# Reordered steps, operand sums and operand preparation for the two seven-product block multiplications at the end of the block

A Trainium2 kernel in Tile, reviewed for correctness before it was run.

## The reference

~~~python
import jax, jax.numpy as jnp
from jax import lax
import numpy as np
D_MODEL = 1024
BATCH = 1
SEQ = 1024
DEPTH = 1
GRID_W = 64
CTX_LEN = 256
CONV_WIDTH = D_MODEL
CONV_KERNEL = 31
N_HEADS = 16
N_KV_HEADS = 4
HEAD_DIM = 64
GROUP = N_HEADS // N_KV_HEADS
ATTN_WIDTH = N_HEADS * HEAD_DIM
KV_WIDTH = N_KV_HEADS * HEAD_DIM
Q_BLOCK = 128
ROPE_THETA = 10000.0
ROPE_AXIS_DIM = HEAD_DIM // 2
EPS = 1e-6
ATTN_SCALE = HEAD_DIM ** -0.5
IN_SPLITS = (2 * CONV_WIDTH, CONV_WIDTH, ATTN_WIDTH, KV_WIDTH, KV_WIDTH, ATTN_WIDTH, 2 * D_MODEL)
IN_WIDTH = sum(IN_SPLITS)
IN_OFFSETS = tuple(int(o) for o in np.cumsum(IN_SPLITS)[:-1])
kernel_name = "hybrid_conformer_gqa_prefix_dit_block"
def rms_norm(x, g):
    xf = x.astype(jnp.float32)
    y = xf * lax.rsqrt(jnp.mean(xf * xf, axis=-1, keepdims=True) + EPS)
    return (y * g.astype(jnp.float32)).astype(x.dtype)
def layer_norm(x, g, b):
    xf = x.astype(jnp.float32)
    mu = jnp.mean(xf, axis=-1, keepdims=True)
    var = jnp.mean(jnp.square(xf - mu), axis=-1, keepdims=True)
    y = (xf - mu) * lax.rsqrt(var + EPS)
    return (y * g.astype(jnp.float32) + b.astype(jnp.float32)).astype(x.dtype)
def axial_rope_tables(n_tokens):
    rows = n_tokens // GRID_W
    row = jnp.repeat(jnp.arange(rows, dtype=jnp.float32), GRID_W)
    col = jnp.tile(jnp.arange(GRID_W, dtype=jnp.float32), rows)
    inv_freq = ROPE_THETA ** (-jnp.arange(0, ROPE_AXIS_DIM, 2, dtype=jnp.float32) / ROPE_AXIS_DIM)
    ang = jnp.concatenate([row[:, None] * inv_freq, col[:, None] * inv_freq], axis=-1)
    return jnp.cos(ang), jnp.sin(ang)
def apply_rope(x, cos, sin):
    cos = cos.astype(x.dtype)[None, :, None, :]
    sin = sin.astype(x.dtype)[None, :, None, :]
    x1, x2 = jnp.split(x, 2, axis=-1)
    return jnp.concatenate([x1 * cos - x2 * sin, x2 * cos + x1 * sin], axis=-1)
def gqa_attend(qblk, k_all, v_all):
    s = jnp.einsum('bqkgd,bskd->bkgqs', qblk, k_all).astype(jnp.float32) * ATTN_SCALE
    p = jax.nn.softmax(s, axis=-1).astype(v_all.dtype)
    return jnp.einsum('bkgqs,bskd->bqkgd', p, v_all)
def latent_attention(q, k_all, v_all):
    b, n = q.shape[0], q.shape[1]
    nblk = n // Q_BLOCK
    qb = q.reshape(b, nblk, Q_BLOCK, N_KV_HEADS, GROUP, HEAD_DIM).transpose(1, 0, 2, 3, 4, 5)
    o = lax.map(lambda qblk: gqa_attend(qblk, k_all, v_all), qb)
    return o.transpose(1, 0, 2, 3, 4, 5).reshape(b, n, ATTN_WIDTH)
def conv_module(u, gate, conv_w, conv_b, ln_g, ln_b, w_conv_out):
    a, g = jnp.split(u, 2, axis=-1)
    y = a * jax.nn.sigmoid(g)
    pad = CONV_KERNEL // 2
    y = lax.conv_general_dilated(
        y, conv_w[:, None, :], window_strides=(1,), padding=[(pad, pad)],
        dimension_numbers=('NWC', 'WIO', 'NWC'), feature_group_count=CONV_WIDTH) + conv_b
    y = jax.nn.silu(layer_norm(y, ln_g, ln_b))
    y = y * jax.nn.silu(gate)
    return y @ w_conv_out
def split_proj(p):
    return jnp.split(p, IN_OFFSETS, axis=-1)
def merge_branches(y_conv, y_attn, gm, w_out):
    ga, gb = jnp.split(gm, 2, axis=-1)
    return (jax.nn.sigmoid(ga) * y_conv + jax.nn.sigmoid(gb) * y_attn) @ w_out
def setup_inputs(seed: int = 0) -> dict:
    key = jax.random.key(seed)
    ks = jax.random.split(key, 20)
    f32 = jnp.float32
    def nrm(k, shape, scale):
        return jax.random.normal(k, shape, f32) * scale
    L, D = DEPTH, D_MODEL
    return {
        "x": nrm(ks[0], (BATCH, SEQ, D), 1.0),
        "c": nrm(ks[1], (BATCH, D), 1.0),
        "ctx": nrm(ks[2], (BATCH, CTX_LEN, D), 1.0),
        "c_ctx": nrm(ks[3], (D,), 1.0),
        "w_mod": nrm(ks[4], (L, D, 3 * D), 0.5 * D ** -0.5),
        "b_mod": nrm(ks[5], (L, 3 * D), 0.02),
        "g_pre": 1.0 + nrm(ks[6], (L, D), 0.02),
        "g_post": 1.0 + nrm(ks[7], (L, D), 0.02),
        "w_in": nrm(ks[8], (L, D, IN_WIDTH), D ** -0.5),
        "conv_w": nrm(ks[9], (L, CONV_KERNEL, CONV_WIDTH), CONV_KERNEL ** -0.5),
        "conv_b": nrm(ks[10], (L, CONV_WIDTH), 0.02),
        "ln_g": 1.0 + nrm(ks[11], (L, CONV_WIDTH), 0.02),
        "ln_b": nrm(ks[12], (L, CONV_WIDTH), 0.02),
        "w_conv_out": nrm(ks[13], (L, CONV_WIDTH, D), CONV_WIDTH ** -0.5),
        "q_norm_g": 1.0 + nrm(ks[14], (L, HEAD_DIM), 0.02),
        "k_norm_g": 1.0 + nrm(ks[15], (L, HEAD_DIM), 0.02),
        "w_attn_out": nrm(ks[16], (L, ATTN_WIDTH, D), ATTN_WIDTH ** -0.5),
        "w_out": nrm(ks[17], (L, D, D), D ** -0.5),
    }
def reference(x, c, ctx, c_ctx, w_mod, b_mod, g_pre, g_post, w_in, conv_w, conv_b,
              ln_g, ln_b, w_conv_out, q_norm_g, k_norm_g, w_attn_out, w_out):
    b, n, _ = x.shape
    cos, sin = axial_rope_tables(n)
    for l in range(DEPTH):
        last = l == DEPTH - 1
        sh, sc, gt = jnp.split(jax.nn.silu(c) @ w_mod[l] + b_mod[l], 3, axis=-1)
        shc, scc, gtc = jnp.split(jax.nn.silu(c_ctx) @ w_mod[l] + b_mod[l], 3, axis=-1)
        h = rms_norm(x, g_pre[l]) * (1.0 + sc[:, None, :]) + sh[:, None, :]
        hc = rms_norm(ctx, g_pre[l]) * (1.0 + scc) + shc
        ua, gate_a, q, k, v, gate_b, gm = split_proj(h @ w_in[l])
        ua_c, gate_a_c, q_c, k_c, v_c, gate_b_c, gm_c = split_proj(hc @ w_in[l])
        q = apply_rope(rms_norm(q.reshape(b, n, N_HEADS, HEAD_DIM), q_norm_g[l]), cos, sin)
        k = apply_rope(rms_norm(k.reshape(b, n, N_KV_HEADS, HEAD_DIM), k_norm_g[l]), cos, sin)
        v = v.reshape(b, n, N_KV_HEADS, HEAD_DIM)
        k_c = rms_norm(k_c.reshape(b, CTX_LEN, N_KV_HEADS, HEAD_DIM), k_norm_g[l])
        v_c = v_c.reshape(b, CTX_LEN, N_KV_HEADS, HEAD_DIM)
        k_all = jnp.concatenate([k, k_c], axis=1)
        v_all = jnp.concatenate([v, v_c], axis=1)
        o = latent_attention(q, k_all, v_all)
        y_attn = (o * jax.nn.silu(gate_b)) @ w_attn_out[l]
        y_conv = conv_module(ua, gate_a, conv_w[l], conv_b[l], ln_g[l], ln_b[l], w_conv_out[l])
        out = merge_branches(y_conv, y_attn, gm, w_out[l])
        x_new = x + gt[:, None, :] * rms_norm(out, g_post[l])
        if not last:
            q_c = rms_norm(q_c.reshape(b, CTX_LEN, N_KV_HEADS, GROUP, HEAD_DIM), q_norm_g[l])
            o_c = gqa_attend(q_c, k_c, v_c).reshape(b, CTX_LEN, ATTN_WIDTH)
            y_attn_c = (o_c * jax.nn.silu(gate_b_c)) @ w_attn_out[l]
            y_conv_c = conv_module(ua_c, gate_a_c, conv_w[l], conv_b[l], ln_g[l], ln_b[l], w_conv_out[l])
            out_c = merge_branches(y_conv_c, y_attn_c, gm_c, w_out[l])
            ctx = ctx + gtc * rms_norm(out_c, g_post[l])
        x = x_new
    return x
_drawn_inputs = setup_inputs
def setup_inputs(seed=0):
    import zlib
    import numpy as np
    out = dict(_drawn_inputs(seed))
    spreads = {}
    factors = {'ctx': 5.832,
     'g_pre': 6.549,
     'g_post': 25.922,
     'conv_b': 21.974,
     'ln_g': 38.173,
     'ln_b': 38.435,
     'q_norm_g': 8.0,
     'k_norm_g': 8.0}
    for name, (base, spread) in spreads.items():
        noise = np.random.default_rng([zlib.crc32(name.encode()), seed]).standard_normal(out[name].shape)
        drawn = base * np.exp(spread * noise) if base else spread * noise
        out[name] = __import__('jax').numpy.asarray(drawn.astype(out[name].dtype))
    for name, factor in factors.items():
        out[name] = (out[name] * factor).astype(out[name].dtype)
    return out
~~~

## The kernel before

This version passed the check below.

Parts that the change does not touch are left out, as marked.

~~~python
from contextlib import ExitStack
import numpy as np
import concourse.bass as bass
import concourse.tile as tile
from concourse import mybir
from concourse.masks import make_identity
from concourse._compat import with_exitstack
F32 = mybir.dt.float32
F32R = mybir.dt.float32r
AF = mybir.ActivationFunctionType
ALU = mybir.AluOpType
AX = mybir.AxisListType
PSUM = bass.MemoryType.PSUM
DRAM = bass.MemoryType.DRAM
P = 128
D = 1024
T = 1024
CT = 256
KD = 8
NT = 8
HD = 64
NH = 16
NG = 4
TAPS = 31
PAD = 15
EPS = 1e-6
SCALE = HD ** -0.5
NKC = (T + CT) // P
@with_exitstack
def block_kernel(ctx: ExitStack, tc: tile.TileContext, x, cx, cc, wmod, bmodT, bmodg, vecs, gpost,
                 wkv, wq, wch, wco, wao, wout, convw, qg, kg, rcos, rsin, out):
    nc = tc.nc
    SP = nc.sync
# ... lines 34 to 42 left out
    PE, V, S, G = (Ordered(e) for e in (nc.tensor, nc.vector, nc.scalar, nc.gpsimd))
    const = ctx.enter_context(tc.tile_pool(name="const", bufs=1))
    dram = ctx.enter_context(tc.tile_pool(name="scratch", bufs=1, space=DRAM))
    sb = ctx.enter_context(tc.tile_pool(name="sb", bufs=1))
# ... lines 47 to 51 left out
    def tl(tag, shape, bufs, dtype=F32, pool="sb"):
        return pools[pool].tile(list(shape), dtype, tag=tag, bufs=bufs, name=nm(tag))
    def opened(name, side="left"):
        p = tc.tile_pool(name=nm(name), bufs=1, side=side, reuse_waits="tile")
# ... lines 56 to 60 left out
    def share(bufs):
        p = tc.tile_pool(name=nm("share"), bufs=1, space=PSUM, reuse_waits="tile")
# ... lines 63 to 66 left out
    def pt(tag, shape=(P, 512), dtype=F32):
        for _, pool, bufs in shares:
            if tag in bufs:
                return pool.tile(list(shape), dtype, tag=tag, bufs=bufs[tag], name=nm("p" + tag))
    share({"pj": 2})
    share({"m": 2, "o": 2})
    share({"s": 2})
    def halves(n, tag="t2", pool="sb"):
        t = [[[tl(tag, (P, 512), 32, F32R, pool) for _ in range(2)] for _ in range(n)] for _ in range(2)]
        return [[[t[hf][k][i] for hf in range(2)] for i in range(2)] for k in range(n)]
    def f32(ap):
        return ap.bitcast(F32)
    def split(hi, lo, src, he=None, le=None):
        if he is V or he is G:
            he.tensor_copy(hi, src)
# ... lines 82 to 90 left out
    ident = const.tile([P, P], F32, name="ident")
    make_identity(nc, ident)
    ones = const.tile([P, P], F32, name="ones")
    V.memset(ones[:], 1.0)
    mhalf = const.tile([P, 20], F32, name="mhalf")
    V.memset(mhalf[:], -0.5)
    cT = const.tile([P, KD, 2], F32, name="cT")
    SP.dma_start(out=cT[:], in_=cc)
    vec = const.tile([P, 4, KD], F32, name="vec")
    cvb, lng, lnb, gpre = (vec[:, i, :] for i in range(4))
    bmT = const.tile([P, 16], F32, name="bmT")
    cw = const.tile([P, KD, TAPS], F32, name="cw")
    lngh = const.tile([P, KD], F32, name="lngh")
    lnbh = const.tile([P, KD], F32, name="lnbh")
    gq = const.tile([P, 2, HD], F32, name="gq")
# ... lines 106 to 175 left out
    sc = const.tile([P, KD, 2], F32, name="sc")
# ... lines 177 to 179 left out
    ss = const.tile([P, 10], F32, name="ss")
    rs = const.tile([P, 10], F32, name="rs")
# ... lines 182 to 193 left out
    modc = const.tile([P, 2, KD, 2], F32, name="modc")
    colA = const.tile([P, KD, 2], F32, name="colA")
# ... lines 196 to 217 left out
    def mod_cols(q, rows):
# ... lines 219 to 225 left out
        for part in range(2):
            V.tensor_tensor(out=modc[:, part, ks, :], in0=pc[:, :, 64 + 32 * part:66 + 32 * part],
                            in1=modc[:, part, ks, :], op=ALU.add)
        V.scalar_tensor_tensor(out=colA[:, ks, :], in0=modc[:, 1, ks, :], scalar=1.0,
                               in1=gpre[:, ks].unsqueeze(2).to_broadcast([P, 2, 2]), op0=ALU.add, op1=ALU.mult)
    def transposed(k, tag):
        hf = int(tag == "m")
# ... lines 233 to 236 left out
    def staged(k):
        p = transposed(k, ("s", "o", "pj")[k % 3])
        (S.copy if k % 2 else V.tensor_copy)(st0[k][:], p[:])
    def modulated(k, hf):
        if hf:
            hT[k][1].append(tl("t2", (P, 512), 32, F32R))
        hi, lo = hT[k][0][hf], hT[k][1][hf]
        src = transposed(k, "m")[:] if hf else st0[k][:]
        h = tl("ts", (P, 512), 4)
        S.activation(h[:], src, AF.Identity, scale=colA[:, k, 0:1], bias=modc[:, 0, k, 0:1])
        split(hi[:], lo[:], h[:], S if k % 2 else V)
    cH = [(tl("ch", (P, 4, 256), 4, F32R, "st"), tl("ch", (P, 4, 256), 4, F32R, "st")) for _ in range(2)]
    def modulated_ctx(half):
        for k2 in range(2):
# ... lines 251 to 260 left out
            yield 1
            split(cH[half][0][:, ks, :], cH[half][1][:, ks, :], h[:], V)
            yield 2
    FIRST = (8, 0, 16)
    w0 = [([], []) for _ in FIRST]
    raw0 = {}
    def first_load(j, half):
        raw0[j, half] = tl("wraw", (P, 4, P), 3, pool="st")
        SP.dma_start(out=raw0[j, half][:], in_=wch[FIRST[j]][:, 4 * half:4 * half + 4, :])
    def first_split(j, half, le=G):
        if j < 2:
            hi, lo = tl("whi", (P, 4, P), 4, F32R)[:], tl("wlo", (P, 4, P), 4, F32R)[:]
        else:
            t = tl("y4", (P, 8, P), 3, F32R)
            hi, lo = t[:, 0:4, :], t[:, 4:8, :]
        split(hi, lo, raw0[j, half][:], le=le)
        w0[j][0].append(hi)
        w0[j][1].append(lo)
    p0 = {}
    def first_jobs(js, ks, hf):
# ... lines 281 to 287 left out
    AB, C, ABC = (0, 1), (2,), (0, 1, 2)
# ... lines 289 to 376 left out
    def rope_tables():
        tcos, tsin = tl("blk", (P, NT, 32), 4, pool="A"), tl("blk", (P, NT, 32), 4, pool="A")
        SP.dma_start(out=tcos[:], in_=rcos)
        SP.dma_start(out=tsin[:], in_=rsin)
        yield 6
        for i in range(2):
            CC = tl("rope", (P, NT, HD), 4, pool="A")
            SS = tl("rope", (P, NT, HD), 4, pool="A")
            for hh in range(2):
                a, b = hh * 32, (1 - hh) * 32
                V.tensor_tensor(out=CC[:, :, a:a + 32], in0=tcos[:, :, 0:32],
                                in1=gq[:, i, a:a + 32].unsqueeze(1).to_broadcast([P, NT, 32]), op=ALU.mult)
                V.scalar_tensor_tensor(out=SS[:, :, a:a + 32], in0=tsin[:, :, 0:32], scalar=(1.0 if hh else -1.0),
                                       in1=gq[:, i, b:b + 32].unsqueeze(1).to_broadcast([P, NT, 32]),
                                       op0=ALU.mult, op1=ALU.mult)
                yield 2
            rope.append((CC, SS))
    khiD = [dram.tile([HD, T + CT], F32, name=nm("khiD")) for _ in range(NG)]
    kloD = [dram.tile([HD + 1, T + CT], F32, name=nm("kloD")) for _ in range(NG)]
    vD = [dram.tile([P, NKC, HD], F32, name=nm("vD")) for _ in range(NG)]
    r1D = [dram.tile([P, T], F32, name=nm("r1D")) for _ in range(NH)]
    accD = [dram.tile([P, T], F32, name=nm("accD")) for _ in range(KD)]
    gaD = [dram.tile([P, T], F32, name=nm("gaD")) for _ in range(KD)]
    tgaD = [dram.tile([P, T], F32, name=nm("tgaD")) for _ in range(KD)]
    tgbD = [dram.tile([P, T], F32, name=nm("tgbD")) for _ in range(KD)]
    ogD = [dram.tile([P, T], F32, name=nm("ogD")) for _ in range(KD)]
    gbD = [dram.tile([P, T], F32, name=nm("gbD")) for _ in range(KD)]
    mcD = [dram.tile([P, T], F32, name=nm("mcD")) for _ in range(KD)]
    recD = [dram.tile([1024], F32, name=nm("recD")) for _ in range(NH)]
    gtD = dram.tile([2, 512], F32, name="gtD")
    opD = [[[dram.tile([P, 2, 512], F32, name=nm("opD")) for _ in range(4)] for _ in range(8)] for _ in range(2)]
    def kv_piece(src, vst, i):
        S.copy(vst[:, i, :], src)
    def kstage(src, c0, g, pool):
        hi, lo = tl("kst", (HD, 256), 8, F32R, pool), tl("kst", (HD, 256), 8, F32R, pool)
        S.copy(hi[:], src)
        V.tensor_tensor(out=lo[:], in0=src, in1=f32(hi[:]), op=ALU.subtract)
        SP.dma_start(out=khiD[g][:, c0:c0 + 256], in_=f32(hi[:]))
        SP.dma_start(out=kloD[g][0:HD, c0:c0 + 256], in_=f32(lo[:]))
    def head_rstd(sq, n, pool):
        st = tl("stat", (P, n), 4, pool=pool)
        V.tensor_reduce(out=st[:], in_=sq, axis=AX.X, op=ALU.add)
        V.tensor_scalar(out=st[:], in0=st[:], scalar1=1.0 / HD, scalar2=EPS, op0=ALU.mult, op1=ALU.add)
        r = tl("stat", (P, n), 4, pool=pool)
        G.tensor_tensor(out=r[:], in0=st[:], in1=mhalf[:, :n], op=ALU.pow)
        return r
    def ones_rows():
        for g in range(NG):
            SP.dma_start(out=kloD[g][HD:HD + 1, :].rearrange("o (a b) -> (o a) b", b=P), in_=ones[0:NKC, :])
    def ctx_kv():
        whi, wlo, raws = [], [], []
        for k in range(0, KD, 2):
            raws.append(tl("x4", (P, 2, 512), 10, pool="st"))
            SP.dma_start(out=raws[-1][:], in_=wkv[:, k:k + 2, :])
        yield 0
        for raw in raws:
            hi, lo = tl("x4", (P, 2, 512), 10, F32R, "st"), tl("x4", (P, 2, 512), 10, F32R, "st")
            split(hi[:], lo[:], raw[:])
            whi += [hi[:, 0, :], hi[:, 1, :]]
            wlo += [lo[:, 0, :], lo[:, 1, :]]
# ... lines 437 to 439 left out
        for m in range(2):
# ... lines 441 to 444 left out
            for g in range(NG):
                kv_piece(p[:, g, 1, :], vst[g], m)
            S.copy(kc[:, m, :, :], p[:, :, 0, :])
            yield 1
        for g in range(NG):
# ... lines 450 to 467 left out
    def group_w(g):
        gw[g] = [], []
        raws = []
        def load(k):
            raws.append(tl("wgr", (P, 2, 384), 4, pool="wg"))
            SP.dma_start(out=raws[-1][:, :, 0:128], in_=wkv[:, k:k + 2, g * 128:(g + 1) * 128])
            SP.dma_start(out=raws[-1][:, :, 128:384], in_=wq[g, :, k:k + 2, :])
        for k in range(0, KD, 2):
            load(k)
        yield 6
        for k in range(0, KD, 2):
            hi, lo = tl("wgh", (P, 2, 384), 4, F32R, "wg"), tl("wgl", (P, 2, 384), 4, F32R, "wg")
            split(hi[:], lo[:], raws[k // 2][:], le=G)
            for i in range(2):
                gw[g][0].append(hi[:, i, :])
                gw[g][1].append(lo[:, i, :])
            yield 2 if g else 4
    SUB, ADD = ALU.subtract, ALU.add
    LEFT = ((1, 0, None), (2, 1, None), (4, 3, None), (5, 3, (2, ADD, 3)), (7, 2, (0, SUB, 2)), (6, 0, (3, SUB, 0)),
            (3, 1, (1, SUB, 0)))
    RIGHT = ((1, 0, None), (2, 2, None), (3, 3, None), (5, 0, (1, SUB, 0)), (7, 1, (3, SUB, 1)), (6, 3, (3, SUB, 0)),
             (4, 2, (2, SUB, 3)))
    RAW = {(0, 2): lambda t: wao[t][:, 4:8, :].rearrange("p k c -> p (k c)"),
           (1, 1): lambda t: wout[t * P:(t + 1) * P, 0:512],
           (1, 2): lambda t: wout[(t + 4) * P:(t + 5) * P, 0:512],
           (1, 3): lambda t: wout[(t + 4) * P:(t + 5) * P, 512:1024]}
    def operands():
        for side in range(2):
            for t in range(4):
                for u in range(2):
                    b = [tl("blk", (P, 256), 4, pool="A") for _ in range(4)]
                    for i in range(4):
                        r, c = divmod(i, 2)
                        if side == 0:
                            src = wao[t + 4 * r][:, 4 * c + 2 * u:4 * c + 2 * u + 2, :]
                            SP.dma_start(out=b[i][:].rearrange("p (k c) -> p k c", c=P), in_=src)
                        else:
                            c0 = c * 512 + u * 256
                            SP.dma_start(out=b[i][:], in_=wout[(t + 4 * r) * P:(t + 4 * r + 1) * P, c0:c0 + 256])
                    yield 4
                    for n, i, f in (LEFT, RIGHT)[side]:
                        if f:
                            G.tensor_tensor(out=b[i][:], in0=b[f[0]][:], in1=b[f[2]][:], op=f[1])
                        if (side, n) in RAW:
                            continue
                        w = tl("opw", (P, 2, 256), 2, F32R, "A")
                        split(w[:, 0, :], w[:, 1, :], b[i][:], G, G)
                        yield 2
                        SP.dma_start(out=opD[side][n][t][:, :, u * 256:u * 256 + 256], in_=f32(w[:]))
    R1 = {}
    def qkv_mm(g, q):
        whi, wlo = gw[g]
        vst = tl("vst", (P, 2, HD), 3, F32, "A")
        st = tl("stat", (P, 10), 4, pool="A")
        pp = []
        for i in range(2):
            m = q * 2 + i
            p = pt("o", (P, 6, HD))
            for k in range(KD):
                hi, lo = (hT[k][j][m // 4][:, m % 4 * P:(m % 4 + 1) * P] for j in range(2))
                mm3(p[:].rearrange("p a c -> p (a c)"), hi, lo, whi[k], wlo[k], k == 0, k == KD - 1)
            yield
            with urgent():
                kv_piece(p[:, 1, :], vst, i)
            for j in range(5):
                junk = tl("sq", (P, HD), 2, pool="A")
                S.activation(junk[:], p[:, j + (j > 0), :], AF.Square, accum_out=st[:, 5 * i + j:5 * i + j + 1])
            pp.append(p)
            yield
        SP.dma_start(out=vD[g][:, q * 2:q * 2 + 2, :], in_=vst[:])
        V.tensor_scalar(out=st[:], in0=st[:], scalar1=1.0 / HD, scalar2=EPS, op0=ALU.mult, op1=ALU.add)
        r = tl("stat", (P, 10), 4, pool="A")
        G.tensor_tensor(out=r[:], in0=st[:], in1=mhalf[:, :10], op=ALU.pow)
# ... lines 541 to 548 left out
    def qkv_rope(g, q, zt):
        z, tmp = zt
        ms = slice(q * 2, q * 2 + 2)
        for (a, b, tab) in ((0, 1, 1), (1, 5, 0)):
            CC, SS = rope[tab]
            n = b - a
            for hh in range(2):
                l, h = hh * 32, (1 - hh) * 32
                V.tensor_tensor(out=tmp[:, :, a:b, l:l + 32], in0=z[:, :, a:b, h:h + 32],
                                in1=SS[:, ms, l:l + 32].unsqueeze(2).to_broadcast([P, 2, n, 32]), op=ALU.mult)
            V.tensor_tensor(out=z[:, :, a:b, :], in0=z[:, :, a:b, :],
                            in1=CC[:, ms, :].unsqueeze(2).to_broadcast([P, 2, n, HD]), op=ALU.mult)
        V.tensor_tensor(out=z[:], in0=z[:], in1=tmp[:], op=ALU.add)
    def qkv_tr(g, q, ztr):
        z = ztr[0]
# ... lines 564 to 576 left out
        for e in range(2):
            R = R1[g, q // 2, e]
            src = p[e * HD:(e + 1) * HD, :, :]
            S.copy(R[0:HD, :, c0:c0 + 256], src)
            V.tensor_tensor(out=R[HD:P, :, c0:c0 + 256], in0=src, in1=f32(R[0:HD, :, c0:c0 + 256]), op=ALU.subtract)
            if q % 2:
# ... lines 583 to 585 left out
    taps = []
    tap_ins = [None]
    def pump(n):
        for _ in range(min(n, len(taps))):
            taps.pop(0)()
    def conv_jobs(j):
        st = {}
        def gate(w, hf):
            if hf == 0:
                st["y"] = tl("y4", (P, T), 3)
            st[hf] = tl("ts", (P, 512), 4)
            yield from proj(w, hT, hf, lambda p, tok: S.activation(st[hf][:], p[:], AF.Tanh, scale=0.5))
        def value(w, hf):
            yield from proj(w, hT, hf, lambda p, tok: V.scalar_tensor_tensor(
                out=st["y"][:, tok], in0=st[hf][:], scalar=1.0, in1=p[:], op0=ALU.add, op1=ALU.mult))
            if hf:
                conv_taps(j, st["y"])
        return [(wch[8 + j], gate), (wch[j], value)]
    def conv_first():
        y = tl("y4", (P, T), 3)
        for hf in range(2):
            tok = slice(hf * 512, hf * 512 + 512)
            t = tl("ts", (P, 512), 4)
            S.activation(t[:], p0[0, hf][:], AF.Tanh, scale=0.5)
            V.scalar_tensor_tensor(out=y[:, tok], in0=t[:], scalar=1.0, in1=p0[1, hf][:], op0=ALU.add, op1=ALU.mult)
        conv_taps(0, y)
    in_psum = [True, 0]
    def conv_taps(j, y):
        st = {}
        def first():
            if j == 0 or not in_psum[0]:
                st["acc"] = tl("acc", (P, T), 2)
            else:
                if j == 1:
                    unshare(1)
# ... lines 621 to 624 left out
        def tap(i):
            o = i - PAD
            a, b = max(0, -o), min(T, T - o)
            acc = st["acc"]
            to = acc
            if in_psum[1] == j and (i == TAPS - 1 or not in_psum[0]):
                st["acc"] = to = tl("acc", (P, T), 2)
                for c, d in ((0, a), (b, T)):
                    if c < d:
                        S.copy(to[:, c:d], acc[:, c:d])
                in_psum[1] = 0
            tap_ins[0] = V.scalar_tensor_tensor(out=to[:, a:b], in0=y[:, a + o:b + o], scalar=cw[:, j, i:i + 1],
                                                in1=acc[:, a:b], op0=ALU.mult, op1=ALU.add)
        def last():
            acc = st["acc"]
            if j == 0:
                G.tensor_copy(ysum[:], acc[:])
            else:
                G.tensor_tensor(out=ysum[:], in0=ysum[:], in1=acc[:], op=ALU.add)
            SP.dma_start(out=accD[j][:], in_=acc[:])
        taps.append(first)
        for i in range(TAPS):
            if i != PAD:
                taps.append(lambda i=i: tap(i))
        q = taps.pop()
        taps.append(lambda: (q(), last()))
    def tanh_job(src, dst):
        def ev(p, tok):
            t = tl("ts", (P, 512), 4)
            S.activation(t[:], p[:], AF.Tanh, scale=0.5)
            SP.dma_start(out=dst[:, tok], in_=t[:])
        return src, lambda w, hf: proj(w, hT, hf, ev)
    def silu_out(p, dst):
        t = tl("ts", (P, 512), 4)
        S.activation(t[:], p[:], AF.Tanh, scale=0.5)
        V.scalar_tensor_tensor(out=t[:], in0=t[:], scalar=1.0, in1=p[:], op0=ALU.add, op1=ALU.mult)
        SP.dma_start(out=dst, in_=t[:])
    def silu_job(src, dst):
        return src, lambda w, hf: proj(w, hT, hf, lambda p, tok: silu_out(p, dst[:, tok]))
    NW = NH
    NS = NW * NKC
    BATCH = 5
    LEAD = 8
# ... lines 668 to 764 left out
    def pair_end(w):
# ... lines 766 to 772 left out
        O = tl("O", (P, 512), 1, pool="B")
        V.tensor_tensor(out=O[:], in0=sgs.pop(w)[:], in1=acc_o.pop(w)[:], op=ALU.mult)
        dn = tl("og", (P, 2, P), 2, pool="B")
        S.copy(dn[:], p[:])
        dc = tl("dc", (P, 8), 2, pool="B")
        SP.dma_start(out=dc[:], in_=dn[0:P:32, :, :])
# ... lines 779 to 789 left out
    HALVES = (slice(0, 512), slice(512, T))
    def ln_rows(src, bias):
# ... lines 792 to 794 left out
        c = tl("lnc", (P, NT), 3, pool="B")
        V.tensor_scalar(out=c[:], in0=p[:, :, 0], scalar1=1.0 / D, scalar2=bias, op0=ALU.mult, op1=ALU.add)
        return c
    def ln_spread(c):
        d = tl("acc", (P, T), 2)
        for hf in range(2):
            p = pt("m")
            for m in range(4):
                PE.transpose(p[:, m * P:(m + 1) * P], c[:, hf * 4 + m:hf * 4 + m + 1].to_broadcast([P, P]), ident[:])
            S.copy(d[:, hf * 512:(hf + 1) * 512], p[:])
        return d
    def ln_mean():
# ... lines 807 to 812 left out
    def ln_var():
# ... lines 814 to 820 left out
        for j in range(KD):
# ... lines 822 to 828 left out
            if j == 0:
                S.activation(sq[:], a[j][:], AF.Square)
            else:
                b = tl("y4", (P, T), 3)
                S.activation(b[:], a[j][:], AF.Square)
                G.tensor_tensor(out=sq[:], in0=sq[:], in1=b[:], op=ALU.add)
            yield 2
        yield 6
# ... lines 837 to 843 left out
    def z_prep():
# ... lines 845 to 849 left out
        for j in range(KD):
# ... lines 851 to 864 left out
            for tok in HALVES:
                V.scalar_tensor_tensor(out=a[j][:, tok], in0=th[:, tok], scalar=1.0, in1=a[j][:, tok], op0=ALU.add,
                                       op1=ALU.mult)
                yield 1
# ... lines 869 to 872 left out
    def z_split(hf):
# ... lines 874 to 883 left out
        for j in range(KD):
            if j + 2 < KD:
                load(j + 2)
            split(zt[j][0][hf][:], zt[j][1][hf][:], a[j][:])
            yield 1 + j % 2
    GP = []
    def last_split():
        yield from z_split(1)
        GP.append(tl("ysum", (P, T), 1))
        yield 1
        yield from post_gate(GP[0])
    def conv_out_job(j):
        def ev(p, tok):
            t = tl("ts", (P, 512), 4)
            SP.dma_start(out=t[:], in_=tgaD[j][:, tok])
            V.scalar_tensor_tensor(out=t[:], in0=t[:], scalar=1.0, in1=p[:], op0=ALU.add, op1=ALU.mult)
            SP.dma_start(out=mcD[j][:, tok], in_=t[:])
        return wco[j], lambda w, hf: proj(w, zt, hf, ev)
    def post_gate(GP):
        rows = tl("acc", (P, T), 2)
        for k in range(0, KD, 2):
            w = []
            for i in range(2):
                w.append(tl("y4", (P, T), 3))
                SP.dma_start(out=w[i][:], in_=wmod[(k + i) * P:(k + i + 1) * P, 2 * D:3 * D])
            yield 5
# ... lines 910 to 915 left out
            for i in range(2):
                for hf in range(2):
                    c = 64 * i + 32 * hf
                    r = rows[32 * hf:32 * hf + 1, 0:512]
                    if k + i:
                        V.tensor_tensor(out=r, in0=r, in1=p[c:c + 1, :], op=ALU.add)
                    else:
                        S.copy(r, p[c:c + 1, :])
        yield 2
        for hf in range(2):
            SP.dma_start(out=gtD[hf:hf + 1, :], in_=rows[32 * hf:32 * hf + 1, 0:512])
        SP.dma_start(out=GP[:], in_=gtD[:].rearrange("a b -> (a b)").partition_broadcast(P))
        b = [tl("y4", (P, T), 3) for _ in range(2)]
        SP.dma_start(out=b[0][:], in_=bmodg.partition_broadcast(P))
        SP.dma_start(out=b[1][:], in_=gpost.partition_broadcast(P))
        yield 8
        V.tensor_tensor(out=GP[:], in0=GP[:], in1=b[0][:], op=ALU.add)
        yield 2
        V.scalar_tensor_tensor(out=GP[:], in0=GP[:], scalar=0.125, in1=b[1][:], op0=ALU.mult, op1=ALU.mult)
    STEPS = [(0, n) for n in (1, 5, 2, 7, 6, 3, 4)] + [(1, n) for n in (1, 7, 6, 5, 4, 3, 2)]
    XB, YB = ("s", "s", "pj", "pj"), ("m", "m", "o", "o")
    O4 = []
    M4 = [[None] * 4 for _ in range(4)]
    data, coef, tmp, gates = {}, {}, {}, {}
    def heads_load():
        O4.extend([[tl("O4", (P, 512), 16, pool="C") for _ in range(4)] for _ in range(4)])
        for b in range(4):
            if b == 3:
                yield
            r, c = divmod(b, 2)
            for t in range(4):
                SP.dma_start(out=O4[b][t][:], in_=ogD[t + 4 * r][:, c * 512:c * 512 + 512])
    def coef_load(i):
        side, n = STEPS[i]
        coef[i] = []
        for t in range(4):
            if i % 2:
                hi, lo = tl("whi", (P, 512), 4, F32R), tl("wlo", (P, 512), 4, F32R)
            else:
                hi, lo = tl("W", (P, 512), 8, F32R, "C"), tl("W", (P, 512), 8, F32R, "C")
            if (side, n) in RAW:
                raw = tl("t2", (P, 512), 32)
                SP.dma_start(out=raw[:], in_=RAW[side, n](t))
                split(hi[:], lo[:], raw[:], le=G)
            else:
                for j, w in enumerate((hi, lo)):
                    SP.dma_start(out=f32(w[:]), in_=opD[side][n][t][:, j, :])
            coef[i].append((hi, lo))
    DATA = [(0, None), (0, (1, SUB, 0)), (2, None), (1, (3, SUB, 1)), (0, (3, SUB, 0)), (3, None), (2, (2, SUB, 0)),
            (0, None), (0, (0, SUB, 1)), (0, (3, SUB, 0)), (1, (1, ADD, 3)), (3, None), (0, (2, SUB, 0)), (2, None)]
    def data_split(i):
        blk = M4 if STEPS[i][0] else O4
        b, f = DATA[i]
        data[i] = []
        for t in range(4):
            if f:
                G.tensor_tensor(out=blk[b][t][:], in0=blk[f[0]][t][:], in1=blk[f[2]][t][:], op=f[1])
            hi, lo = tl("opd", (P, 512), 16, F32R, "C"), tl("opd", (P, 512), 16, F32R, "C")
            split(hi[:], lo[:], blk[b][t][:])
            data[i].append((hi, lo))
    def merge_load(b, t):
        r, c = divmod(b, 2)
        y = gates[b, t] = tl("acc", (P, 2, 512), 2) if t == 3 else tl("y4", (P, 2, 512), 3)
        tok = slice(c * 512, c * 512 + 512)
        SP.dma_start(out=y[:, 0, :], in_=tgbD[t + 4 * r][:, tok])
        SP.dma_start(out=y[:, 1, :], in_=mcD[t + 4 * r][:, tok])
    def merge(b, t, src, add):
        m = M4[b][t] = tl("t2", (P, 512), 32)
        y = gates.pop((b, t))
        (G if b == 3 else V).tensor_tensor(out=m[:], in0=src, in1=add, op=ADD)
        V.scalar_tensor_tensor(out=m[:], in0=y[:, 0, :], scalar=1.0, in1=m[:], op0=ADD, op1=ALU.mult)
        V.scalar_tensor_tensor(out=m[:], in0=m[:], scalar=2.0, in1=y[:, 1, :], op0=ALU.mult, op1=ADD)
    qs = {}
    ys = {}
    xr = {}
    def rows_load(m):
        xr[m] = tl("acc", (P, T), 2) if m % 4 == 3 else tl("y4", (P, T), 3)
        SP.dma_start(out=xr[m][:], in_=x[m * P:(m + 1) * P, :])
    def finish(b, t, src, add, GP):
        r, c = divmod(b, 2)
        m = t + 4 * r
        d = slice(c * 512, c * 512 + 512)
        last = m in qs
        if not last:
            qs[m] = tl("q", (P, 4), 8, pool="C")
        q = qs[m]
        y = ys[m, c] = tl("t2", (P, 512), 32)
        V.tensor_tensor(out=y[:], in0=src, in1=add, op=ADD)
        junk = tl("junk", (P, 512), 1, pool="C")
        S.activation(junk[:], y[:], AF.Square, accum_out=q[:, last:last + 1])
        if not last:
            V.tensor_scalar(out=q[:, 2:3], in0=q[:, 0:1], scalar1=1.0 / (64 * D), scalar2=EPS, op0=ALU.mult, op1=ADD)
        else:
            V.scalar_tensor_tensor(out=q[:, 2:3], in0=q[:, 1:2], scalar=1.0 / (64 * D), in1=q[:, 2:3],
                                   op0=ALU.mult, op1=ADD)
            G.tensor_tensor(out=q[:, 3:4], in0=q[:, 2:3], in1=mhalf[:, 0:1], op=ALU.pow)
        V.tensor_tensor(out=y[:], in0=y[:], in1=GP[:, d], op=ALU.mult)
        if last:
            for h in (1 - c, c):
                y, d = ys[m, h], slice(h * 512, h * 512 + 512)
                V.scalar_tensor_tensor(out=y[:], in0=y[:], scalar=q[:, 3:4], in1=xr[m][:, d], op0=ALU.mult, op1=ADD)
                (S if r else SP).dma_start(out=out[m * P:(m + 1) * P, d], in_=y[:])
    def block_step(i, GP):
        side, n = STEPS[i]
        for t in range(4):
            p = pt((XB, YB)[i % 2][t])
            for k in range(4):
                if side == 0:
                    (whi, wlo), (mhi, mlo) = [[w[:, k * P:k * P + P] for w in coef[i][t]], [d[:] for d in data[i][k]]]
                else:
                    (whi, wlo), (mhi, mlo) = [[d[:, t * P:t * P + P] for d in data[i][k]], [w[:] for w in coef[i][k]]]
                mm3(p[:], whi, wlo, mhi, mlo, k == 0, k == 3)
            e = lambda j: tmp[side, j, t][:]
            if n in (1, 5, 7):
                g = tmp[side, n, t] = tl("O4", (P, 512), 16, pool="C") if side else tl("t2", (P, 512), 32)
                S.copy(g[:], p[:])
            if n == 6:
                u = e(1)
                if side:
                    tmp[side, 0, t] = tl("O4", (P, 512), 16, pool="C")
                    u = e(0)
                V.tensor_tensor(out=u, in0=p[:], in1=e(1), op=ADD)
                if side:
                    G.tensor_tensor(out=e(7), in0=u, in1=e(7), op=ADD)
                else:
                    G.tensor_tensor(out=e(5), in0=u, in1=e(5), op=ADD)
                    merge(3, t, e(5), e(7))
                    G.tensor_tensor(out=e(7), in0=u, in1=e(7), op=ADD)
            if side == 0:
                if n in (2, 3, 4):
                    merge({2: 0, 3: 1, 4: 2}[n], t, p[:], e({2: 1, 3: 5, 4: 7}[n]))
            elif n == 5:
                finish(3, t, p[:], e(7), GP)
                G.tensor_tensor(out=e(0), in0=e(0), in1=e(5), op=ADD)
            elif n in (2, 3, 4):
                finish({2: 0, 3: 1, 4: 2}[n], t, p[:], e({2: 1, 3: 0, 4: 7}[n]), GP)
    gate_jobs = [silu_job(wch[16 + j], gaD[j]) for j in range(1, KD)]
    gate_jobs += [silu_job(wch[24 + j], gbD[j]) for j in range(KD)]
    tanh_jobs = [tanh_job(wch[32 + j], tgaD[j]) for j in range(KD)]
    tanh_jobs += [tanh_job(wch[40 + j], tgbD[j]) for j in range(KD)]
    early = gate_jobs[0:2]
    for j in range(1, KD):
        early += conv_jobs(j)
        for _ in range(2 - j % 2):
            early.append(gate_jobs[len(early) - 2 * j])
    early += gate_jobs[len(early) - 2 * (KD - 1):] + tanh_jobs
    zjobs = [conv_out_job(j) for j in range(KD)]
    NF = 16 * len(early)
    nj = len(early)
    fill = stream(early + zjobs, (nj - 2, nj, nj + KD - 2))
    next(fill)
# ... lines 1067 to 1074 left out
    NB = 12 * 16 + 48
# ... lines 1076 to 1087 left out
    RATE = 0.25
# ... lines 1089 to 1091 left out
    RATE = 0.45
    for d in ck:
        work(d)
    RATE = 0.2
# ... lines 1096 to 1101 left out
    for d in group_w(0):
        work(d)
    prev = None
    per = (NF - done[0] - NB - 72) // 16
    ops = operands()
    rest = 0
    for g in range(NG):
        for q in range(4):
            mm = qkv_mm(g, q)
            next(mm)
            if prev:
                qkv_rope(*prev)
            else:
                pump(3)
            next(mm)
            next(mm)
            pump(3)
            next(mm)
            due = 0 if q == 3 else 1 if (g, q) == (0, 0) else -1
            if q == 2 and g < NG - 1:
                bg = group_w(g + 1)
                next(bg)
            for i in range(per):
# ... lines 1125 to 1127 left out
                if g + q:
                    if rest == 0:
                        rest = next(ops, -1)
                    rest -= 1
                if i == 2 and prev:
                    qkv_tr(*prev)
                if i == 4:
# ... lines 1135 to 1137 left out
                if i == due:
                    d = next(bg, None)
                    due = i + d if d else -1
            if q in (0, 3):
                run(bg)
# ... lines 1143 to 1146 left out
    RATE = 0.5
# ... lines 1148 to 1185 left out
    def later(step, gen):
        late.setdefault(step, []).append(gen)
    def one(f):
        f()
# ... lines 1190 to 1201 left out
    for i in range(2 * NS):
        n, e = divmod(i, 2)
        w, c = divmod(n, NKC)
        at = i % (2 * NKC)
        if w % 4 == 2 and at == 0 and w + 2 < NW:
            load_group(w // 4 + 1)
        if at == 18 - LEAD and w + 2 < NW:
            max_load(w + 2, 0)
            max_load(w + 2, 1)
        if at == 18 and w + 2 < NW:
            row_load(w + 2)
        if at == 8:
# ... lines 1214 to 1217 left out
        if ahead + 1 < NW:
            max_piece(ahead + 1, piece)
            if piece == 2 * NKC - 1:
                max_cols(ahead + 1)
        if at == 22 - LEAD and w + 1 < NW:
            max_rows(w + 1)
        if e and c % BATCH == BATCH - 1:
            weigh(n)
        if e and c == NKC - 1:
            later(i, pair_end(w))
        for g in late.pop(i, []):
            with tc.issue_after(crit[0].ins), urgent():
                d = next(g, None)
            if d is not None:
                later(i + d, g)
        filler(1)
        for hf in range(2):
            if done[0] == NF - 16 + 16 * hf:
                later(i + 1, (z_split(0), last_split())[hf])
    for n in sorted(late):
        for g in late[n]:
            run(g)
    closed(bpp)
    unshare(2)
    share({"m": 2, "o": 2})
    share({"s": 2})
    cpp = opened("C")
    heads = heads_load()
    next(heads)
    coef_load(0)
    filler(12)
    run(heads)
    filler(12)
    data_split(0)
    run(fill)
    coef_load(1)
    data_split(1)
    for t in range(4):
        merge_load(0, t)
    for i in range(14):
        block_step(i, GP[0])
        if i + 2 < 14:
            coef_load(i + 2)
            data_split(i + 2)
        if i in (2, 4, 5):
            for t in range(4):
                merge_load({2: 3, 4: 1, 5: 2}[i], t)
        if i in (7, 11):
            for t in range(4):
                rows_load(t + (4 if i == 7 else 0))
    closed(cpp)
    unshare(3)
_ORDER = ["x", "cx", "cc", "wmod", "bmodT", "bmodg", "vecs", "gpost", "wkv", "wq", "wch", "wco", "wao", "wout",
          "convw", "qg", "kg", "rcos", "rsin"]
def _layout(i):
    f = lambda a: np.asarray(a)
    col = lambda v: f(v).reshape(-1, P).T
    chan = lambda w: f(w).reshape(KD, P, -1, P).transpose(2, 1, 0, 3)
    w_in = f(i["w_in"])[0]
    d = {}
    d["x"] = f(i["x"])[0]
    d["cx"] = f(i["ctx"])[0]
# ... lines 1280 to 1290 left out
    d["wco"] = chan(f(i["w_conv_out"])[0])
    d["wao"] = chan(f(i["w_attn_out"])[0])
    d["wout"] = f(i["w_out"])[0]
    d["convw"] = f(i["conv_w"])[0].reshape(TAPS, KD, P).transpose(2, 1, 0)
    d["qg"] = f(i["q_norm_g"])[0]
    d["kg"] = f(i["k_norm_g"])[0]
    row = np.repeat(np.arange(T // 64, dtype=np.float32), 64)
    cl = np.tile(np.arange(64, dtype=np.float32), T // 64)
    inv = (np.float32(10000.0) ** (-np.arange(0, 32, 2, dtype=np.float32) / np.float32(32))).astype(np.float32)
    ang = np.concatenate([row[:, None] * inv, cl[:, None] * inv], -1).astype(np.float32)
    tok = lambda a: a.reshape(NT, P, 32).transpose(1, 0, 2)
    d["rcos"] = tok(np.cos(ang).astype(np.float32))
    d["rsin"] = tok(np.sin(ang).astype(np.float32))
    return {k: np.ascontiguousarray(v) for k, v in d.items()}
def kernel(**inputs):
# ... lines 1306 to 1310 left out
    for name in _ORDER:
        a = lay[name]
        arrays[f"in_{name}"] = a
        args.append(nc.dram_tensor(f"in_{name}", a.shape, mybir.dt.from_np(a.dtype), kind="ExternalInput").ap())
    args.append(nc.dram_tensor("out_x", (T, D), F32, kind="ExternalOutput").ap())
# ... lines 1316 to 1320 left out
~~~

## The change

The two closing matrix products each use seven block products instead of eight. The change reorders those products so that most recombination sums become a single VectorE add straight out of PSUM, with no extra GpSimd passes or copies. Operand sums are computed ahead of the split that needs them, with a fifth block slot for the sum that must coexist with the four original blocks. Preparation of the weight operands is software-pipelined over ScalarE, GpSimd and DMA with three `opw` buffers, paid for by two fewer `kst` buffers, and one raw weight block now joins the precomputed set.

~~~diff
--- before.py
+++ after.py
@@ -407,9 +407,9 @@
     opD = [[[dram.tile([P, 2, 512], F32, name=nm("opD")) for _ in range(4)] for _ in range(8)] for _ in range(2)]
     def kv_piece(src, vst, i):
         S.copy(vst[:, i, :], src)
     def kstage(src, c0, g, pool):
-        hi, lo = tl("kst", (HD, 256), 8, F32R, pool), tl("kst", (HD, 256), 8, F32R, pool)
+        hi, lo = tl("kst", (HD, 256), 6, F32R, pool), tl("kst", (HD, 256), 6, F32R, pool)
         S.copy(hi[:], src)
         V.tensor_tensor(out=lo[:], in0=src, in1=f32(hi[:]), op=ALU.subtract)
         SP.dma_start(out=khiD[g][:, c0:c0 + 256], in_=f32(hi[:]))
         SP.dma_start(out=kloD[g][0:HD, c0:c0 + 256], in_=f32(lo[:]))
@@ -482,14 +482,12 @@
                 gw[g][0].append(hi[:, i, :])
                 gw[g][1].append(lo[:, i, :])
             yield 2 if g else 4
     SUB, ADD = ALU.subtract, ALU.add
-    LEFT = ((1, 0, None), (2, 1, None), (4, 3, None), (5, 3, (2, ADD, 3)), (7, 2, (0, SUB, 2)), (6, 0, (3, SUB, 0)),
+    LEFT = ((4, 3, None), (1, 0, None), (2, 1, None), (5, 3, (2, ADD, 3)), (7, 2, (0, SUB, 2)), (6, 0, (3, SUB, 0)),
             (3, 1, (1, SUB, 0)))
-    RIGHT = ((1, 0, None), (2, 2, None), (3, 3, None), (5, 0, (1, SUB, 0)), (7, 1, (3, SUB, 1)), (6, 3, (3, SUB, 0)),
-             (4, 2, (2, SUB, 3)))
-    RAW = {(0, 2): lambda t: wao[t][:, 4:8, :].rearrange("p k c -> p (k c)"),
-           (1, 1): lambda t: wout[t * P:(t + 1) * P, 0:512],
+    RIGHT = ((5, 0, (1, SUB, 0)), (7, 1, (3, SUB, 1)), (6, 3, (3, SUB, 0)), (4, 2, (2, SUB, 3)))
+    RAW = {(1, 1): lambda t: wout[t * P:(t + 1) * P, 0:512],
            (1, 2): lambda t: wout[(t + 4) * P:(t + 5) * P, 0:512],
            (1, 3): lambda t: wout[(t + 4) * P:(t + 5) * P, 512:1024]}
     def operands():
         for side in range(2):
@@ -504,17 +502,24 @@
                         else:
                             c0 = c * 512 + u * 256
                             SP.dma_start(out=b[i][:], in_=wout[(t + 4 * r) * P:(t + 4 * r + 1) * P, c0:c0 + 256])
                     yield 4
-                    for n, i, f in (LEFT, RIGHT)[side]:
-                        if f:
-                            G.tensor_tensor(out=b[i][:], in0=b[f[0]][:], in1=b[f[2]][:], op=f[1])
-                        if (side, n) in RAW:
-                            continue
-                        w = tl("opw", (P, 2, 256), 2, F32R, "A")
-                        split(w[:, 0, :], w[:, 1, :], b[i][:], G, G)
-                        yield 2
-                        SP.dma_start(out=opD[side][n][t][:, :, u * 256:u * 256 + 256], in_=f32(w[:]))
+                    todo = (LEFT, RIGHT)[side]
+                    N = len(todo)
+                    w = {}
+                    for n in range(-1, N + 2):
+                        if 1 <= n <= N:
+                            G.tensor_tensor(out=w[n - 1][:, 1, :], in0=b[todo[n - 1][1]][:], in1=f32(w[n - 1][:, 0, :]), op=SUB)
+                        if n >= 2:
+                            SP.dma_start(out=opD[side][todo[n - 2][0]][t][:, :, u * 256:u * 256 + 256], in_=f32(w[n - 2][:]))
+                        if n + 1 < N and todo[n + 1][2]:
+                            x, op, y = todo[n + 1][2]
+                            G.tensor_tensor(out=b[todo[n + 1][1]][:], in0=b[x][:], in1=b[y][:], op=op)
+                        if 0 <= n < N:
+                            w[n] = tl("opw", (P, 2, 256), 3, F32R, "A")
+                            S.copy(w[n][:, 0, :], b[todo[n][1]][:])
+                        if n >= 0:
+                            yield 2
     R1 = {}
     def qkv_mm(g, q):
         whi, wlo = gw[g]
         vst = tl("vst", (P, 2, HD), 3, F32, "A")
@@ -931,12 +936,12 @@
         yield 8
         V.tensor_tensor(out=GP[:], in0=GP[:], in1=b[0][:], op=ALU.add)
         yield 2
         V.scalar_tensor_tensor(out=GP[:], in0=GP[:], scalar=0.125, in1=b[1][:], op0=ALU.mult, op1=ALU.mult)
-    STEPS = [(0, n) for n in (1, 5, 2, 7, 6, 3, 4)] + [(1, n) for n in (1, 7, 6, 5, 4, 3, 2)]
+    STEPS = [(0, n) for n in (1, 2, 6, 5, 3, 7, 4)] + [(1, n) for n in (1, 6, 7, 5, 4, 3, 2)]
     XB, YB = ("s", "s", "pj", "pj"), ("m", "m", "o", "o")
     O4 = []
-    M4 = [[None] * 4 for _ in range(4)]
+    M4 = [[None] * 4 for _ in range(5)]
     data, coef, tmp, gates = {}, {}, {}, {}
     def heads_load():
         O4.extend([[tl("O4", (P, 512), 16, pool="C") for _ in range(4)] for _ in range(4)])
         for b in range(4):
@@ -953,27 +958,42 @@
                 hi, lo = tl("whi", (P, 512), 4, F32R), tl("wlo", (P, 512), 4, F32R)
             else:
                 hi, lo = tl("W", (P, 512), 8, F32R, "C"), tl("W", (P, 512), 8, F32R, "C")
             if (side, n) in RAW:
-                raw = tl("t2", (P, 512), 32)
+                raw = tl("raw", (P, 512), 2, pool="C") if t < 2 else tl("wraw", (P, 512), 2)
                 SP.dma_start(out=raw[:], in_=RAW[side, n](t))
                 split(hi[:], lo[:], raw[:], le=G)
             else:
                 for j, w in enumerate((hi, lo)):
                     SP.dma_start(out=f32(w[:]), in_=opD[side][n][t][:, j, :])
             coef[i].append((hi, lo))
-    DATA = [(0, None), (0, (1, SUB, 0)), (2, None), (1, (3, SUB, 1)), (0, (3, SUB, 0)), (3, None), (2, (2, SUB, 0)),
-            (0, None), (0, (0, SUB, 1)), (0, (3, SUB, 0)), (1, (1, ADD, 3)), (3, None), (0, (2, SUB, 0)), (2, None)]
-    def data_split(i):
-        blk = M4 if STEPS[i][0] else O4
-        b, f = DATA[i]
+    DATA = (0, 2, 4, 0, 3, 1, 2, 0, 4, 0, 1, 3, 4, 2)
+    def data_sum(side, to, a, op, b):
+        blk = (O4, M4)[side]
+        for t in range(4):
+            if to == 4:
+                blk[4][t] = tl("t2", (P, 512), 32)
+            G.tensor_tensor(out=blk[to][t][:], in0=blk[a][t][:], in1=blk[b][t][:], op=op)
+    def data_split(i, le=V):
+        blk = (O4, M4)[STEPS[i][0]][DATA[i]]
         data[i] = []
         for t in range(4):
-            if f:
-                G.tensor_tensor(out=blk[b][t][:], in0=blk[f[0]][t][:], in1=blk[f[2]][t][:], op=f[1])
             hi, lo = tl("opd", (P, 512), 16, F32R, "C"), tl("opd", (P, 512), 16, F32R, "C")
-            split(hi[:], lo[:], blk[b][t][:])
+            split(hi[:], lo[:], blk[t][:], le=le)
             data[i].append((hi, lo))
+    def data_ready(i):
+        if i == 2:
+            data_sum(0, 4, 3, SUB, 0)
+        if i == 3:
+            data_sum(0, 2, 2, SUB, 4)
+        if i == 8:
+            data_sum(1, 0, 0, SUB, 1)
+            data_sum(1, 4, 3, SUB, 0)
+        if i == 10:
+            data_sum(1, 1, 1, ADD, 3)
+        if i == 12:
+            data_sum(1, 4, 2, SUB, 4)
+        data_split(i, G if i == 6 else V)
     def merge_load(b, t):
         r, c = divmod(b, 2)
         y = gates[b, t] = tl("acc", (P, 2, 512), 2) if t == 3 else tl("y4", (P, 2, 512), 3)
         tok = slice(c * 512, c * 512 + 512)
@@ -981,9 +1001,9 @@
         SP.dma_start(out=y[:, 1, :], in_=mcD[t + 4 * r][:, tok])
     def merge(b, t, src, add):
         m = M4[b][t] = tl("t2", (P, 512), 32)
         y = gates.pop((b, t))
-        (G if b == 3 else V).tensor_tensor(out=m[:], in0=src, in1=add, op=ADD)
+        V.tensor_tensor(out=m[:], in0=src, in1=add, op=ADD)
         V.scalar_tensor_tensor(out=m[:], in0=y[:, 0, :], scalar=1.0, in1=m[:], op0=ADD, op1=ALU.mult)
         V.scalar_tensor_tensor(out=m[:], in0=m[:], scalar=2.0, in1=y[:, 1, :], op0=ALU.mult, op1=ADD)
     qs = {}
     ys = {}
@@ -1025,31 +1045,33 @@
                 else:
                     (whi, wlo), (mhi, mlo) = [[d[:, t * P:t * P + P] for d in data[i][k]], [w[:] for w in coef[i][k]]]
                 mm3(p[:], whi, wlo, mhi, mlo, k == 0, k == 3)
             e = lambda j: tmp[side, j, t][:]
-            if n in (1, 5, 7):
-                g = tmp[side, n, t] = tl("O4", (P, 512), 16, pool="C") if side else tl("t2", (P, 512), 32)
-                S.copy(g[:], p[:])
-            if n == 6:
-                u = e(1)
-                if side:
-                    tmp[side, 0, t] = tl("O4", (P, 512), 16, pool="C")
-                    u = e(0)
-                V.tensor_tensor(out=u, in0=p[:], in1=e(1), op=ADD)
-                if side:
-                    G.tensor_tensor(out=e(7), in0=u, in1=e(7), op=ADD)
-                else:
-                    G.tensor_tensor(out=e(5), in0=u, in1=e(5), op=ADD)
-                    merge(3, t, e(5), e(7))
-                    G.tensor_tensor(out=e(7), in0=u, in1=e(7), op=ADD)
-            if side == 0:
-                if n in (2, 3, 4):
-                    merge({2: 0, 3: 1, 4: 2}[n], t, p[:], e({2: 1, 3: 5, 4: 7}[n]))
+            new = lambda: tl("O4", (P, 512), 16, pool="C") if side else tl("t2", (P, 512), 32)
+            plus = lambda j, k: V.tensor_tensor(out=e(j), in0=p[:], in1=e(k), op=ADD)
+            fin = lambda b, j: finish(b, t, p[:], e(j), GP) if side else merge(b, t, p[:], e(j))
+            if n == 1:
+                tmp[side, 1, t] = new()
+                S.copy(e(1), p[:])
+            elif n == 6:
+                tmp[side, 0, t] = new() if side else tmp[side, 1, t]
+                plus(0, 1)
+            elif n == 7 and side:
+                tmp[side, 7, t] = new()
+                plus(7, 0)
+            elif n == 7:
+                fin(3, 5)
+                tmp[side, 7, t] = tmp[side, 0, t]
+                plus(7, 0)
+            elif n == 5 and side:
+                fin(3, 7)
+                tmp[side, 5, t] = tmp[side, 0, t]
+                plus(5, 0)
             elif n == 5:
-                finish(3, t, p[:], e(7), GP)
-                G.tensor_tensor(out=e(0), in0=e(0), in1=e(5), op=ADD)
-            elif n in (2, 3, 4):
-                finish({2: 0, 3: 1, 4: 2}[n], t, p[:], e({2: 1, 3: 0, 4: 7}[n]), GP)
+                tmp[side, 5, t] = new()
+                plus(5, 0)
+            else:
+                fin(*{2: (0, 1), 3: (1, 5), 4: (2, 7)}[n])
     gate_jobs = [silu_job(wch[16 + j], gaD[j]) for j in range(1, KD)]
     gate_jobs += [silu_job(wch[24 + j], gbD[j]) for j in range(KD)]
     tanh_jobs = [tanh_job(wch[32 + j], tgaD[j]) for j in range(KD)]
     tanh_jobs += [tanh_job(wch[40 + j], tgbD[j]) for j in range(KD)]
@@ -1247,22 +1269,25 @@
     coef_load(0)
     filler(12)
     run(heads)
     filler(12)
-    data_split(0)
+    data_ready(0)
+    data_ready(1)
+    data_sum(0, 0, 1, SUB, 0)
+    data_sum(0, 1, 3, SUB, 1)
     run(fill)
     coef_load(1)
-    data_split(1)
+    O4.append([None] * 4)
     for t in range(4):
         merge_load(0, t)
     for i in range(14):
         block_step(i, GP[0])
         if i + 2 < 14:
             coef_load(i + 2)
-            data_split(i + 2)
-        if i in (2, 4, 5):
+            data_ready(i + 2)
+        if i in (1, 4, 5):
             for t in range(4):
-                merge_load({2: 3, 4: 1, 5: 2}[i], t)
+                merge_load({1: 1, 4: 3, 5: 2}[i], t)
         if i in (7, 11):
             for t in range(4):
                 rows_load(t + (4 if i == 7 else 0))
     closed(cpp)
~~~

## The check

The check is the build for the chip, then a run in the instruction-level simulator with its race detector on. The run must end, and the outputs must be finite and agree with the reference within bounds. The ways it can end:

A. it passes
B. a data race: two accesses to the same memory (SBUF, PSUM or DRAM) that nothing orders, a PSUM bank conflict among them
C. a semaphore race: a wait that different increments can meet, or an increment or clear that is not ordered with a wait and can change what the wait sees
D. deadlock or hang: instructions wait on each other for ever, whether the build finds the cycle, the simulator stops, or the run times out
E. NaN or inf turns up in an output or on the way
F. wrong values: finite, but they differ from the reference by more than the check allows
G. a read of memory that was never written or still holds another tile's data, or an access out of bounds
H. the build refuses the kernel: no space, an operand or instruction that the hardware rules do not allow, or a check of the builder such as low-precision accumulation
I. the chip stops the program with an error

## The review, before the run

**Operand preparation, `operands()`.** Trip n writes the low part of n-1, stores n-2, forms the sum for n+1, then copies the high part of n. The sum for n+1 therefore runs before copy n and low part n, so neighbouring entries must not share a destination block. LEFT destinations are 3,0,1,3,2,0,1 and RIGHT destinations are 0,1,3,2, so none repeat. Moving `(4, 3, None)` to the front saves the original b3 before `(2, ADD, 3)` overwrites it. The range reaches N+1, so the last store is issued. `w[n]` is stored at trip n+2 and `w[n+3]` is allocated at n+3, so three `opw` slots suffice. Safe.

**Yields.** The generator now spans 304 steps against 224 before. The drain after the loop is not shown and is presumably `run(ops)`.

**Space.** `opw` grows by 2 KiB and `kst` shrinks by 2 KiB. Pool C gains 4 KiB for `raw`. The visible tags suggest that this phase is close to the limit, so a small doubt remains.

**Recombination, side 0.** e1=P1, block 0 = P2+e1, e0=P6+P1 in place after block 0 is taken, e5=P5+e0, block 1 = P3+e5, block 3 = P7+e5, e7=P7+e0, block 2 = P4+e7. This matches the old algebra.

**Recombination, side 1.** e0=P6+e1, e7=P7+e0, block 3 = P5+e7, e5=P5+e0, then blocks 2, 1 and 0. Also the same.

**Engines.** `merge` now always uses VectorE, which is needed because block 3 takes its `src` from PSUM. Each add has one PSUM input.

**Gate loads.** Block 1 is loaded after step 1 and merged at step 4. Block 3 is loaded after 4 and merged at 5. Block 2 is loaded after 5 and merged at 6. Safe.

**Data sums, side 0.** O0 and O2 are split before `data_sum(0, 0, 1, SUB, 0)` changes O0. O4[4] = O3-O0 and then O2 = O2-O4[4], both as before. `O4.append` precedes the first use of index 4, at the end of trip 0. Safe.

**t2 slots.** Through step 6, and counting M4[4], allocations are eight groups of four, so 32. Later groups reuse slots whose last readers are already past. No cyclic wait is visible. `opd` holds two steps of eight tiles, and the `O4` tag needs 12 of 16 on side 1.

**Data sums, side 1.** M0 = M0-M1, M4[4] = M3-M0 and M1 = M1+M3 are correct. Step 12 then needs M2 - M4[4], with M4[4] the value made for step 8. The call is `data_sum(1, 4, 2, SUB, 4)`, so `to` and `b` are both 4.

Inside the loop, `if to == 4: blk[4][t] = tl("t2", (P, 512), 32)` runs first and replaces the list entry. The next line evaluates `in1=blk[b][t][:]` with b=4, which is now that fresh tile. The old tile holding M3-(M0-M1) is no longer referenced.

The GpSimd subtract is thus both the first writer and a reader of a tile with no earlier write. Its slot is a recycled `t2` slot, since the 32 slots have gone round by then (32 tiles, then four `ys` tiles in step 10, then these four). The bytes read belong to an earlier tile.

No dependency can supply the missing value, and nothing makes the two tiles the same. The old code wrote M0 in place with `(0, (2, SUB, 0))`, so it had no such case. The other two calls with `to == 4` have b=0 and are unaffected.

The call runs unconditionally through `data_ready(12)` at the end of trip 10, for all four t. The simulator refuses a GpSimd subtract's read of bytes still owned by an earlier tile, so it should stop there before any output comparison. If it did not stop, blocks 1 of the final product would be wrong.

**Least trusted place:** `data_sum` with `to` equal to `b`.

Chances: A 2%, B 1%, C 1%, D 2%, E 1%, F 4%, G 84%, H 4%, I 1%.

Forecast: G

## The result

The version read memory that it had not written, or went out of bounds.

~~~text
RuntimeError: Attempt to read data for sbuf tensor t2_3240_13191 (id: 2135) accessed memory that's potentially conflicting with
  - t2_3025_12368 (line 53, id: 1951)
~~~

## The repair

A later version passed the same check. Against the failing version:

~~~diff
--- before.py
+++ after.py
@@ -964,19 +964,19 @@
                 split(hi[:], lo[:], raw[:], le=G)
             else:
                 for j, w in enumerate((hi, lo)):
                     SP.dma_start(out=f32(w[:]), in_=opD[side][n][t][:, j, :])
             coef[i].append((hi, lo))
     DATA = (0, 2, 4, 0, 3, 1, 2, 0, 4, 0, 1, 3, 4, 2)
     def data_sum(side, to, a, op, b):
         blk = (O4, M4)[side]
         for t in range(4):
-            if to == 4:
+            if to == 4 != b:
                 blk[4][t] = tl("t2", (P, 512), 32)
             G.tensor_tensor(out=blk[to][t][:], in0=blk[a][t][:], in1=blk[b][t][:], op=op)
     def data_split(i, le=V):
         blk = (O4, M4)[STEPS[i][0]][DATA[i]]
         data[i] = []
         for t in range(4):
             hi, lo = tl("opd", (P, 512), 16, F32R, "C"), tl("opd", (P, 512), 16, F32R, "C")
             split(hi[:], lo[:], blk[t][:], le=le)
             data[i].append((hi, lo))
~~~

## Why

**The fault.** Three lines of `data_sum` and one call cause it.

- `if to == 4:` followed by `blk[4][t] = tl("t2", (P, 512), 32)` replaces the list entry with a new tile.
- `G.tensor_tensor(out=blk[to][t][:], in0=blk[a][t][:], in1=blk[b][t][:], op=op)` looks up `blk[b][t]` only afterwards.
- `data_sum(1, 4, 2, SUB, 4)` passes 4 both as destination and as second operand.

`data_sum(1, 4, 3, SUB, 0)`, called for step 8, leaves M3-M0 in `M4[4]`, with M0 already reduced by M1. Step 12 needs M2 minus that value. At the end of trip 10, `data_ready(12)` drops the reference to the stored tile. It then issues a subtract whose output and second input are both the new tile. No earlier instruction writes that tile, so its slot still holds a former tile's bytes. The simulator refuses that read.

**The tool's message.** Its "line 53" is the body of `tl`, through which every such tile passes, so the line alone does not identify the call. The numbers do. Assume one name per `tl` or `pt` call, and none in the helpers left out.

- In trip 3, t=0, `new()` makes the side-0 tile e(5). After it, t=1 to 3 use 6 names, `coef_load(5)` 8 and `data_split(5)` 8, so 22.
- Trips 4 to 9 use 28, 32, 28, 28, 24 and 24 names, so 164. Trips 5, 6 and 7 include the raw tiles, the first `M4[4]` and `rows_load`.
- Trip 10 uses 16 names in `block_step`, 12 in `coef_load(12)` and 1 for the first new sum tile, so 29.

The total is 215, which is 3240 - 3025. Of these names 3 + 24 + 4 = 31 are PSUM tiles. The remaining 184 equal the difference of the printed ids, 2135 - 1951. So the refused tile is the t=0 sum for step 12, and the earlier tile is the t=0 e(5).

The slot history agrees. Eight groups of four `t2` tiles are taken from trip 0 to trip 6, which uses all 32 slots. Two more groups follow: the `ys` tiles in trip 10, then the sums. Of the first eight, `O4[4]` is finished first, in trip 1, and e(5) next, in trip 5. Recycling in order of release gives the sums the e(5) slots.

**The repair.** The one changed line is `if to == 4 != b:`, which Python reads as `to == 4 and 4 != b`. For the step-12 call it is false, so no tile is made. The subtract then reads the stored M3-M0 and overwrites it in place, as the old code did with `(0, (2, SUB, 0))`. This is a cure: the operand becomes the intended one. The two other calls with `to` equal to 4 have `b` equal to 0 and still allocate.

The diff changes nothing else. The reordered `STEPS`, the pipelined `operands()`, the smaller `kst`, the new `raw` tiles and the moved gate loads all stay in the version that passed, so none of them had to change.

**Not settled.** The body of `nm` is left out, so the naming rule is inferred from two differences that fit exactly. No run shows what values the failing version would have produced without the refusal.

## On a chip

By the code, it would do harm: nothing would stop the read, and the subtract would form M2 minus leftover bytes, by the count above an old e(5) block, giving finite wrong numbers. Product 3 on side 1 enters block 1, and `finish` shares one `q[:, 3:4]` between both halves of a row, so output rows 0 to 511 would be wrong. This rests on the code alone and was not run.

## The review in hindsight

The review was right in letter and cause. The deciding step was noting that in `data_sum(1, 4, 2, SUB, 4)` "`to` and `b` are both 4" and then following evaluation order: allocation first, lookup of `in1` second. It also compared this with the old in-place form and saw that the other two calls are unaffected.

Two points fell short. "If it did not stop, blocks 1 of the final product would be wrong" understates the damage. `finish` adds the squares of both column halves into one `q` and scales both with `q[:, 3:4]`, so block 0's rows would be spoiled as well.

The phrase "the 32 slots have gone round" suggests plain rotation. The message points to e(5), made in trip 3, which fits order of release: the oldest group, e(1), lives on as e(0) and e(7) until trip 6. Neither point affects the forecast.

## What to carry to other kernels

When a helper allocates a destination and then looks up its operands by index, check every call for a destination index equal to an operand index; a new handle stored under that index hides the old value. This is easy to introduce when an in-place update is rewritten around a newly allocated scratch entry. List the calls with their arguments and say for each whether the operand lookup comes before or after the allocation. In a recycled tag such a tile can hold another tile's bytes, as the simulator's message here showed.
